# A change to a kernel

A Trainium2 kernel in raw Bass. Each change is traced through the code before it is run; then its result is given, and at the end why.

## The inputs

From the reference program:

~~~python
D_MODEL = 1024
BATCH = 1
SEQ = 512
DEPTH = 2
N_A_LAYERS = DEPTH // 2
N_B_LAYERS = DEPTH - N_A_LAYERS
PLE_DIM = 256
NORM_EPS = 1e-6
DN_HEADS = 8
DN_DK = 128
DN_DV = 128
DN_CONV = 4
DN_CHUNK = 64
DN_QK = DN_HEADS * DN_DK
DN_V = DN_HEADS * DN_DV
DN_IN = 2 * DN_QK + 2 * DN_V + 2 * DN_HEADS
DIL_CONFIGS = ((128, 1), (512, 4), (2048, 16))
N_ATT_GROUPS = len(DIL_CONFIGS)
HEAD_DIM = 128
Q_PER_GROUP = 4
KV_PER_GROUP = 2
Q_REP = Q_PER_GROUP // KV_PER_GROUP
ATT_BLOCK = 128
ALIBI_MAX = 8.0
Q_WIDTH = N_ATT_GROUPS * Q_PER_GROUP * HEAD_DIM
KV_WIDTH = N_ATT_GROUPS * 2 * KV_PER_GROUP * HEAD_DIM
ATT_OUT = Q_PER_GROUP * HEAD_DIM
MOE_GROUPS = 4
MOE_EXPERTS_PER_GROUP = 8
MOE_EXPERTS = MOE_GROUPS * MOE_EXPERTS_PER_GROUP
MOE_TOPK = 2
MOE_HIDDEN = 512
MOE_BLOCK = 128
kernel_name = 'yoco_deltanet_dilated_hmoe'
~~~

The reference program's inputs, by name, type and shape:

~~~text
x: float32 [1, 512, 1024]
p: float32 [2, 1, 512, 256]
a_norm: float32 [1, 1024]
a_w_in: float32 [1, 1024, 4112]
a_conv: float32 [1, 4, 3072]
a_A_log: float32 [1, 8]
a_dt_bias: float32 [1, 8]
a_o_norm: float32 [1, 128]
a_w_out: float32 [1, 1024, 1024]
kv_norm: float32 [1024]
w_kv: float32 [1024, 1536]
k_norm: float32 [3, 128]
b_norm: float32 [1, 1024]
b_w_q: float32 [1, 1024, 1536]
b_q_norm: float32 [1, 3, 128]
b_w_out: float32 [1, 512, 1024]
ffn_norm: float32 [2, 1024]
w_router_group: float32 [2, 1024, 4]
b_router_group: float32 [2, 4]
w_router_expert: float32 [2, 1024, 32]
b_router_expert: float32 [2, 32]
w1: float32 [2, 32, 1024, 512]
w3: float32 [2, 32, 1024, 512]
w2: float32 [2, 32, 512, 1024]
ple_norm: float32 [2, 1024]
w_ple_gate: float32 [2, 1024, 1024]
w_ple_proj: float32 [2, 256, 1024]
~~~

## The kernel

This version passes the check below. Parts that the changes do not touch are left out, as marked.

~~~python
from contextlib import ExitStack
import concourse.bass as bass
from concourse import mybir
import numpy as np
F32 = mybir.dt.float32
BF16 = mybir.dt.bfloat16
I32 = mybir.dt.int32
ACT = mybir.ActivationFunctionType
ALU = mybir.AluOpType
AX = mybir.AxisListType
P = 128
D = 1024
SEQ = 512
NT = SEQ // P
DC = D // P
HALF = 512
# ... lines 17 to 19 left out
CONV = 4
QKV = 3 * HEADS * DK
GROUPS, QPG, KVPG, HD = 3, 4, 2, 128
DILS, WINDOW = (1, 4, 16), 128
MG, ME = 4, 8
EXPERTS = MG * ME
PAIRS = EXPERTS // 2
FF = 512
FC = FF // P
SLOTS = 64
BIG = 1e30
# ... lines 31 to 33 left out
def wait(eng, sem, value):
    if isinstance(value, int) and value <= 0:
        return
    eng.wait_ge(sem, value)
class Chain:
    def __init__(self, eng, sem, start=0):
        self.eng, self.sem, self.n, self.start = eng, sem, 0, start
    def link(self, ins):
        self.n += 1
        ins.then_inc(self.sem, 1)
        self.eng.wait_ge(self.sem, self.start + self.n)
class Ring:
# ... lines 46 to 48 left out
    def load(self, sp, slot, dst, src):
        if self.free[slot]:
            sp.wait_ge(*self.free[slot])
        sp.dma_start(dst, src).then_inc(self.landed[slot], 16)
    def arrived(self, pe, slot, i=0):
        pe.wait_ge(self.landed[slot], (self.takes[slot] + 1 + i) * 16)
    def taken(self, slot, sem, value):
        self.takes[slot] += 1
        self.free[slot] = (sem, value)
# ... lines 58 to 65 left out
PIECES, SLOTS_IN_RING = 6, 10
TURN = 5
GATE = 0
LOGITS, ODD = MG + EXPERTS, 64
# ... lines 70 to 77 left out
def load_expert_pair(k, layer, pair, load):
    for m, (w, chunks) in enumerate(((k.w1, DC), (k.w3, DC), (k.w2, FC))):
        src = w[layer].rearrange("(q e) (p c) n -> q p e (c n)", e=2, c=chunks)
        for half in range(2):
            load(2 * m + half,
                 src[bass.ds(pair, 1), :, :, half * 2048:(half + 1) * 2048].rearrange("q p e x -> (q p) e x"))
def of_both(memory):
    return memory.rearrange("p (e x) -> p e x", e=2)
def prefetch_experts(sp, k, layer, slots=range(RING)):
    def load(m, src):
        if m in slots:
            k.R.load(sp, m, of_both(slot_memory(k, m)), src)
    load_expert_pair(k, layer, 0, load)
def prefetch_second(sp, k, layer, m, dead):
    def load(piece, src):
        if piece == m:
            sp.dma_start(of_both(slot_memory(k, piece_slot(1, m)[0])), src).then_inc(k.landed_more[m], 16)
    sp.wait_ge(*dead)
    load_expert_pair(k, layer, 1, load)
# ... lines 97 to 105 stand in the diff
        k.sem(f"{tag}_{name}") for name in
        ("ss", "ss_odd", "var", "std", "rstd", "xn", "xn_odd", "turned", "xnT", "xnT_odd"))
    return s
def norm_chunk(pe, s, c):
    pe.wait_ge(s.xnT_odd if c % 2 else s.xnT, c // 2 + 1)
def norm_scalar(act, k, s, gain, fresh=True, meanwhile=None, banks=DC):
# ... lines 112 to 115 left out
    for c in range(1, DC, 2):
        act.wait_ge(s.turned, c + 1)
        act.activation(k.xnT[:, c, :], k.bank[c % banks][:, :], ACT.Copy, scale=gain[:, c:c + 1]).then_inc(s.xnT_odd, 1)
def norm_scalar_rows(act, k, s, arrived=None, tiles=range(0, NT, 2)):
# ... lines 120 to 126 left out
    for t in range(1, NT, 2):
        act.activation(k.xn[:, t, :], k.H[:, t, :], ACT.Copy, scale=k.rstd[:, t:t + 1]).then_inc(s.xn_odd, 1)
def load_sqrt_table(act, k):
    act.activation(k.scrap[:, :], k.eps, ACT.Sqrt)
def norm_vector(dve, k, s, gain, fresh=True, banks=DC):
    if fresh:
        norm_vector_rows(dve, k, s)
    for c in range(0, DC, 2):
        dve.wait_ge(s.turned, c + 1)
        dve.tensor_scalar(k.xnT[:, c, :], k.bank[c % banks][:, :], gain[:, c:c + 1], None,
                          ALU.mult).then_inc(s.xnT, 1)
def norm_vector_rows(dve, k, s, arrived=None, tiles=range(1, NT, 2)):
# ... lines 139 to 145 left out
    dve.tensor_scalar(k.var[:, :], k.ss[:, :], 1.0 / D, EPS, ALU.mult, ALU.add).then_inc(s.var, 1)
# ... lines 147 to 156 left out
def variance(dve, k, s, by_scalar, by_vector):
    dve.wait_ge(s.ss_odd, by_vector)
    dve.wait_ge(s.ss, by_scalar)
    dve.tensor_scalar(k.var[:, :], k.ss[:, :], 1.0 / D, EPS, ALU.mult, ALU.add).then_inc(s.var, 1)
# ... lines 161 to 166 left out
def raw_chunk_scalar(act, k, s, c, gain, banks):
    act.wait_ge(s.turned, c + 1)
    act.activation(k.xnT[:, c, :], k.bank[c % banks][:, :], ACT.Copy, scale=gain[:, c:c + 1]).then_inc(s.xnT_odd, 1)
def raw_chunk_vector(dve, k, s, c, gain, banks):
    dve.wait_ge(s.turned, c + 1)
    dve.tensor_scalar(k.xnT[:, c, :], k.bank[c % banks][:, :], gain[:, c:c + 1], None, ALU.mult).then_inc(s.xnT, 1)
def turn_residual(pe, k, s, banks):
    for c in range(DC):
        if c >= banks:
            norm_chunk(pe, s, c - banks)
        for t in range(NT):
            last = pe.transpose(k.bank[c % banks][:, t * P:(t + 1) * P], k.H[:, t, c::DC], k.ident)
        last.then_inc(s.turned, 1)
# ... lines 180 to 189 left out
def gate_semaphores(k):
    g = norm_semaphores(k, "dg")
    g.x = [(k.sem(f"dg_x{t}"), 16) for t in range(NT)]
    (g.early, g.late, g.cb, g.ab, g.eb, g.shifted, g.es, g.ln, g.eA, g.glog, g.sums, g.eG, g.diff, g.steps,
     g.acts) = (
        k.sem(f"dg_{name}") for name in
# ... lines 196 to 198 left out
def gates_tensor(pe, k, g):
    pe.wait_ge(g.early, k.n_early)
# ... lines 201 to 208 left out
def gates_sums(pe, k, g):
# ... lines 210 to 212 left out
    pe.matmul(k.bank[3][:, NT * HEADS:2 * NT * HEADS], k.ones, glog, start=True, stop=True).then_inc(g.sums, 1)
def gates_scalar(act, k, g):
    norm_scalar_rows(act, k, g, g.x)
    act.wait_ge(g.early, k.n_early)
    norm_scalar(act, k, g, k.g_a, fresh=False)
    act.activation(k.consts_b[:, 0, :], k.ones, ACT.Copy).then_inc(g.cb, 1)
    act.activation(k.consts_b[:, 1, :], k.before, ACT.Copy).then_inc(g.cb, 1)
# ... lines 220 to 226 left out
    act.wait_ge(g.sums, 1)
# ... lines 228 to 233 left out
def gates_vector(dve, k, g):
    norm_vector_rows(dve, k, g, g.x)
    dve.wait_ge(g.early, k.n_early)
# ... lines 237 to 265 left out
FIRST_LEVEL = BLOCK.bit_length() - 1
# ... lines 267 to 269 left out
def load_half_head(k, h, what):
    half = k.R.flat(what).rearrange("p (b x) -> p b x", b=2)[:, h % 2, :]
    return half, k.w_heads[h, what]
def delta_semaphores(k):
    s = Net()
    (s.proj_qk, s.proj_vz, s.conv, s.conv_v, s.cstep, s.sil, s.sil_v, s.sil_z, s.sq, s.ssq, s.grow, s.gB,
     s.clip, s.ln, s.rn, s.qkn, s.grams, s.turned, s.dec, s.eg, s.kt, s.L, s.A, s.qg, s.vstep, s.zeroed,
     s.exported, s.blocks, s.init, s.inv, s.flipped, s.returned, s.C, s.tok, s.v_turned, s.X, s.Xs, s.Y, s.Vs,
     s.Z, s.Ts, s.W, s.nW, s.u, s.us, s.dS, s.St, s.o, s.osq, s.oss, s.ln_o, s.rn_o, s.og_step, s.og) = (
         k.sem(f"dn_{name}") for name in
# ... lines 280 to 284 left out
    s.qk_landed = [k.sem(f"dn_qk_landed{i}") for i in range(2)]
    s.vz_landed = [k.sem(f"dn_vz_landed{i}") for i in range(2)]
    s.inverse = [k.sem(f"dn_inverse{i}") for i in range(2)]
    return s
def invert_blocks(pool, k, s, g):
    part = slice(64 * g, 64 * (g + 1))
    L = k.Lb[part, :].rearrange("p (i j) -> p i j", i=BLOCK)
    T = k.Tb[part, :].rearrange("p (i j) -> p i j", i=BLOCK)
# ... lines 293 to 307 left out
def delta(k, loads, following):
    g = gate_semaphores(k)
    done, added = k.sem("dn_done"), k.sem("dn_added")
    s = delta_semaphores(k)
    R = k.R
    bank = k.bank
# ... lines 314 to 319 left out
    with nc_block(k) as block:
        @block.tensor
        def _(pe):
# ... lines 323 to 397 left out
            def recur(h, rest):
                T, V = k.T[:, h % 2, :, :], k.V[:, h % 2, :, :]
# ... lines 400 to 485 left out
        def _(dve):
            def conv(x, out, at, arrived, stepped, finished):
# ... lines 488 to 491 left out
                for n in range(1, CONV):
                    dve.wait_ge(s.cstep, stepped + n)
                    ins = dve.scalar_tensor_tensor(out[:, n:], x[:, 0:SEQ - n], tap(CONV - 1 - n), out[:, n:],
# ... lines 495 to 558 left out
            def recur(h):
                T, V = k.T[:, h % 2, :, :], k.V[:, h % 2, :, :]
                for l in range(JOINS):
# ... lines 562 to 567 left out
                    else:
                        dve.wait_ge(s.Z, h + 1)
                        even = blocks(T, FIRST_LEVEL, 0)
# ... lines 571 to 574 left out
                    odd = blocks(V, FIRST_LEVEL + l, 1)
# ... lines 576 to 608 left out
        def _(act):
# ... lines 610 to 673 left out
        def _(pool):
# ... lines 675 to 680 left out
        def _(sp):
            per = P // BLOCK
            def weights(h, what):
# ... lines 684 to 686 left out
                dst, src = load_half_head(k, h, what)
# ... lines 688 to 714 left out
            def w_out(n):
                sp.wait_ge(*((s.proj_qk, 2 * HEADS) if n == 0 else (s.proj_vz, 2 * HEADS)))
                sp.dma_start(R.flat(n).rearrange("p (h n) -> p h n", h=HEADS),
                             k.w_out[:, :, n * HALF:(n + 1) * HALF]).then_inc(R.landed[n], 16)
# ... lines 719 to 747 left out
def feature_semaphores(k, tag):
    s = norm_semaphores(k, tag)
    (s.proj, s.sq, s.sums, s.ln, s.rn, s.out, s.scaled, s.vproj, s.v, s.xh, s.xh_odd, s.xq) = (
        k.sem(f"{tag}_{name}") for name in
        ("proj", "sq", "sums", "ln", "rn", "out", "scaled", "vproj", "v", "xh", "xh_odd", "xq"))
    return s
def attend_semaphores(k):
    s = Net()
    (s.S, s.biased, s.peak, s.exp, s.inv, s.prob, s.turned, s.PTa, s.PTb, s.O, s.out, s.dist, s.w_out, s.done,
     s.added) = (
        k.sem(f"at_{name}") for name in
# ... lines 759 to 761 left out
def square(act, k, s, n, bank):
    act.wait_ge(s.proj, n + 1)
    if n >= 2:
        act.wait_ge(s.sums, n - 1)
    act.activation(k.sqr[:, n % 2, :], bank[:, :], ACT.Square).then_inc(s.sq, 1)
def root(act, k, s, n, bank):
    act.wait_ge(s.sums, n + 1)
# ... lines 769 to 781 left out
        out, bank, rnorm = in_residues(out), residues(bank[:, :]), residues(rnorm)
    else:
        bank = bank[:, :]
    dve.scalar_tensor_tensor(out, bank, gain, rnorm, ALU.mult, ALU.mult).then_inc(s.out, 1)
class Keys:
# ... lines 787 to 791 left out
    def units(self):
        return [(0, d) for d in range(NT)] + [(1, d) for d in range(NT)]
    def tensor(self, pe):
        k, s, bank = self.k, self.s, self.k.bank
        norm_tensor(pe, k, s)
        def sums(j):
# ... lines 798 to 800 left out
            pe.matmul(bank[4 + j % 2][:, :], k.ones, k.sqr[:, j % 2, :], start=True, stop=True).then_inc(s.sums, 1)
# ... lines 802 to 827 left out
    def scalar(self, act):
        k, s, bank = self.k, self.s, self.k.bank
        norm_scalar_rows(act, k, s)
        for c in range(1, DC, 2):
            act.wait_ge(s.turned, c + 1)
            act.activation(k.xhT[:, c, :], bank[c][:, :], ACT.Copy).then_inc(s.xh_odd, 1)
            act.wait_ge(s.xh_odd, c // 2 + 1)
            act.activation(k.xnT[:, c, :], k.xhT[:, c, :], ACT.Copy, scale=k.g_kv[:, c:c + 1]).then_inc(s.xnT_odd, 1)
# ... lines 836 to 840 left out
        act.wait_ge(s.xnT, DC // 2)
        for c in range(DC):
            act.activation(k.xhT[:, c, :], k.xhT[:, c, :], ACT.Copy, scale=k.g_b[:, c:c + 1]).then_inc(s.xq, 1)
    def vector(self, dve):
        k, s, bank = self.k, self.s, self.k.bank
        norm_vector_rows(dve, k, s)
        for c in range(0, DC, 2):
# ... lines 848 to 850 left out
            dve.tensor_scalar(k.xnT[:, c, :], k.xhT[:, c, :], k.g_kv[:, c:c + 1], None, ALU.mult).then_inc(s.xnT, 1)
# ... lines 852 to 861 left out
def attention(k, load_out, following):
    kv, q, s = feature_semaphores(k, "kf"), feature_semaphores(k, "qf"), attend_semaphores(k)
    keys = Keys(k, kv)
    bank, R = k.bank, k.R
# ... lines 866 to 879 left out
    with nc_block(k) as block:
        @block.tensor
        def _(pe):
            def sums(n):
                pe.wait_ge(q.sq, n + 1)
                wait(pe, q.ln, n)
                pe.matmul(bank[SUMS][:, :], k.ones, k.sqr[:, n % 2, :], start=True, stop=True).then_inc(q.sums, 1)
# ... lines 887 to 904 left out
            def output(out, u, chunks, first, last):
                t, n = place(u)
                w = R.flat(3).rearrange("p (h n) -> p h n", h=QPG)
                for c in chunks:
                    ins = pe.matmul(out[:, :], k.aoT[:, c, t * P:(t + 1) * P], w[:, c, n * HALF:(n + 1) * HALF],
                                    start=(c == first), stop=(c == last), skip_group_check=True)
                    if c == last:
                        ins.then_inc(s.done, 1)
# ... lines 913 to 947 left out
            for b in range(-2, NB):
# ... lines 949 to 955 left out
                else:
# ... lines 957 to 960 left out
                    if unit >= 2:
                        pe.wait_ge(s.added, unit - 1)
# ... lines 963 to 973 left out
            for u in range(2 * NT):
                if u in (3, 4):
                    pe.wait_ge(s.added, 2 * NT - 4 + u)
# ... lines 977 to 983 left out
        def _(dve):
# ... lines 985 to 1009 left out
            def add(out_bank, u, times):
# ... lines 1011 to 1013 left out
                if times > 2 * NT:
                    dve.wait_ge(s.added, u + 1)
                dve.tensor_tensor(out, out, out_bank[:, :], ALU.add).then_inc(s.added, 1)
# ... lines 1017 to 1039 left out
        def _(act):
# ... lines 1041 to 1050 left out
            for b in range(-2, NB):
                if b >= 0:
                    act.wait_ge(s.turned, b + 1)
                    wait(act, s.O, b)
                    act.activation(k.PTa, bank[TURNED][:, :], ACT.Copy).then_inc(s.PTa, 1)
# ... lines 1056 to 1059 left out
                if b >= 0:
                    act.wait_ge(s.O, b + 1)
                    act.activation(k.aoT[:, blocks[b][0], blocks[b][1]::4], bank[OUT][:, 0:P],
                                   ACT.Copy).then_inc(s.out, 1)
# ... lines 1064 to 1067 left out
        def _(sp):
            sp.wait_ge(kv.vproj, 2 * NT)
            load_out(sp, s.w_out, R.landed[5])
            following(sp, (s.biased, 2 * NB), (s.out, NB))
# ... lines 1072 to 1082 stand in the diff
        norm_chunk(pe, s, c)
# ... lines 1084 to 1095 stand in the diff
        for u in range(t):
            pe.matmul(out, k.ones_b, k.M[:, u, :], start=(u == 0), stop=False)
        pe.matmul(out, k.before_b, k.M[:, t, :], start=(t == 0), stop=True)
    out = k.bank[1][:, NT * EXPERTS:(NT + 1) * EXPERTS]
# ... lines 1100 to 1105 stand in the diff
        squares_scalar(act, k, s, t)
        raw_chunk_scalar(act, k, s, t + 1, gain, DC)
    deviation(act, k, s)
    for c in range(5, DC, 2):
        raw_chunk_scalar(act, k, s, c, gain, DC)
    act.wait_ge(s.rstd, 1)
    for t in range(1, NT, 2):
        act.activation(k.xn[:, t, :], k.H[:, t, :], ACT.Copy, scale=k.rstd[:, t:t + 1]).then_inc(s.xn_odd, 1)
    act.wait_ge(s.sums, 1)
    act.wait_ge(s.cleared, 1)
# ... lines 1116 to 1123 stand in the diff
    for t in range(1, NT, 2):
        squares_vector(dve, k, s, t)
        raw_chunk_vector(dve, k, s, t - 1, gain, DC)
    variance(dve, k, s, NT // 2, NT // 2)
    raw_chunk_vector(dve, k, s, 4, gain, DC)
    inverse_deviation(dve, k, s)
    raw_chunk_vector(dve, k, s, 6, gain, DC)
# ... lines 1131 to 1133 left out
    dve.wait_ge(s.sums, 1)
    odd = slice(ODD, ODD + LOGITS)
    dve.tensor_copy(k.by_expert[odd, :], k.bank[1][odd, :]).then_inc(s.odd, 1)
    ch = s.chain = Chain(dve, s.steps)
    places = k.place.rearrange("p (t s) -> p t s", t=NT)
    dve.tensor_copy(k.aux[:, :, :, 0:2], bcast(places, 2, PAIRS)).then_inc(s.places, 1)
# ... lines 1140 to 1172 left out
def route_pool(pool, k, s):
    pool.memset(k.by_expert[32:ODD, :], 0.0).then_inc(s.cleared, 1)
    pool.wait_ge(s.cleared, 1)
    pool.tensor_tensor(k.both[:, :], k.ident[:, 0:LOGITS], k.ident[:, ODD:ODD + LOGITS], ALU.add).then_inc(s.both, 1)
    pool.memset(k.xg[:, :], 0.0).then_inc(s.blank, 1)
def weigh_tokens(dve, k, s):
# ... lines 1179 to 1188 left out
    parts = k.aux[:, :, :, 2:8].rearrange("p t q (e s) -> p t q e s", e=2)
# ... lines 1190 to 1193 left out
    dve.tensor_tensor(parts[:, :, :, :, 2], weights, parts[:, :, :, :, 1], ALU.subtract).then_inc(s.parts, 1)
def count_passes(dve, k, s, layer):
# ... lines 1196 to 1200 left out
    dve.tensor_scalar(k.extra[:, layer:layer + 1], k.most_i[:, :], SLOTS.bit_length() - 1,
                      None, ALU.logical_shift_right).then_inc(s.extra, 1)
# ... lines 1203 to 1207 left out
def expert_semaphores(k, tag):
    s = Net()
    (s.slots, s.shift, s.ids, s.weighed, s.held, s.index, s.weight, s.weight_now, s.xg, s.xturned, s.xT, s.half0, s.half2,
     s.half4, s.h1, s.h3, s.silu, s.hidden, s.hidden_turned, s.hT, s.yps, s.y, s.hi, s.rest, s.mid, s.low, s.Sb,
     s.spread, s.added, s.fetching) = (
         k.sem(f"{tag}_{name}") for name in
# ... lines 1214 to 1217 left out
def build_slots(dve, k, s, pair, i, alone=False):
# ... lines 1219 to 1228 left out
def identify_tokens(pe, k, s, pair, i, alone=False):
# ... lines 1230 to 1233 left out
        last = pe.matmul(k.bank[4][:, 0:2], k.slot1h[:, t, :],
                         k.aux[:, t, bass.ds(pair, 1), 0:2].rearrange("p q s -> p (q s)"),
                         start=(t == 0), stop=(t == NT - 1))
# ... lines 1237 to 1239 left out
        last = pe.matmul(k.bank[5][:, 0:6], k.slot1h[:, t, :],
                         k.aux[:, t, bass.ds(pair, 1), 2:8].rearrange("p q s -> p (q s)"),
                         start=(t == 0), stop=(t == NT - 1))
    last.then_inc(s.weighed, 1)
def place_slots(dve, k, s, pair, i, alone=False):
# ... lines 1245 to 1251 left out
def weigh_slots(dve, k, s, pair, i):
    dve.wait_ge(s.weighed, i + 1)
    for e in range(2):
        half = slice(e * SLOTS, (e + 1) * SLOTS)
        last = dve.tensor_reduce(k.slot_weight[half, bass.ds(pair, 1)], k.bank[5][half, 3 * e:3 * e + 3], AX.X, ALU.add)
    last.then_inc(s.weight, 1)
def fetch_rows(pool, k, s, layer, i, alone=False):
# ... lines 1259 to 1262 left out
    pool.indirect_dma_start(
        out=k.xg[:, :], out_offset=None, in_=k.rows[layer][:, :],
        in_offset=bass.IndirectOffsetOnAxis(ap=k.index[:, 0:1], axis=0),
        bounds_check=SEQ - 1, oob_is_err=False).then_inc(s.xg, 16)
# ... lines 1267 to 1272 left out
        last = pe.transpose(k.bank[4 + half][:, c * P:(c + 1) * P], k.xg[:, 4 * half + c::DC], k.ident)
    last.then_inc(s.xturned, 1)
def evacuate_rows(dve, k, s, layer, i, half):
    dve.wait_ge(s.xturned, 2 * i + half + 1)
# ... lines 1277 to 1288 left out
def mark_tokens(dve, k, s, pair, i, alone=False):
# ... lines 1290 to 1295 left out
    dve.tensor_scalar(k.Sb[:, :], k.token[:, :], k.held[:, bass.ds(pair, 1)], None, ALU.is_equal).then_inc(s.Sb, 1)
def split_results(dve, k, s, i):
    for n in range(2):
        y, parts = halves_of(k, n)
        dve.wait_ge(s.hi, 2 * i + n + 1)
        dve.tensor_tensor(y, y, parts[0], ALU.subtract).then_inc(s.rest, 1)
    for n in range(2):
        y, parts = halves_of(k, n)
        dve.wait_ge(s.mid, 2 * i + n + 1)
        dve.tensor_tensor(parts[2], y, parts[1], ALU.subtract).then_inc(s.low, 1)
def add_results(dve, k, s, i, js):
    for j in js:
# ... lines 1308 to 1310 left out
        dve.tensor_tensor(out, out, k.bank[6 + j % 2][:, :], ALU.add).then_inc(s.added, 1)
def add_last(dve, k, s, i):
    for m in range(2 * NT):
# ... lines 1314 to 1316 left out
        dve.tensor_tensor(out, out, k.bank[m % 4][:, :], ALU.add).then_inc(s.added, 1)
def spread_last(pe, k, s, i):
    pe.wait_ge(s.Sb, i + 1)
    for m in range(2 * NT):
# ... lines 1321 to 1323 left out
        if m >= 4:
            pe.wait_ge(s.added, 8 * i + m - 3)
# ... lines 1326 to 1328 left out
def spread(pe, k, s, i, js, alone=False):
    for j in js:
# ... lines 1331 to 1334 left out
        if not alone or j >= 2:
            wait(pe, s.added, 8 * i + j - 1)
# ... lines 1337 to 1352 left out
        last = pe.transpose(k.bank[0][:, c * P:(c + 1) * P], k.h[:, c::FC], k.ident)
# ... lines 1354 to 1372 left out
def expert_scalar(act, k, s, i, alone=False):
    before = (lambda sem, value: None) if alone else (lambda sem, value: wait(act, sem, value))
# ... lines 1375 to 1378 left out
    act.activation(k.hT[:, :, :], k.bank[0][:, :].rearrange("p (c n) -> p c n", c=FC), ACT.Copy).then_inc(s.hT, 1)
# ... lines 1380 to 1382 left out
    for n in range(2):
        y, parts = halves_of(k, n)
        act.wait_ge(s.yps, 2 * i + n + 1)
        act.activation(y, k.bank[2 + n][:, :], ACT.Copy, scale=k.weight_now[:, 0:1]).then_inc(s.y, 1)
        act.wait_ge(s.y, 2 * i + n + 1)
        act.activation(parts[0], y, ACT.Copy).then_inc(s.hi, 1)
    for n in range(2):
        y, parts = halves_of(k, n)
        act.wait_ge(s.rest, 2 * i + n + 1)
        act.activation(parts[1], y, ACT.Copy).then_inc(s.mid, 1)
# ... lines 1393 to 1395 left out
def experts_tensor(pe, k, s, r, layer):
    R = k.R
    landed = landed_counts(k, layer)
    def pair(j, q, first=False, last=False):
        i = TURN * j + q
        memory = lambda m: slot_memory(k, piece_slot(q, m)[0])
        def arrived(m):
            slot, time = piece_slot(q, m)
            sem, base = landed[slot]
            pe.wait_ge(sem, j * (16 * TURN * PIECES // SLOTS_IN_RING) + (base + 16 * (time + 1)))
# ... lines 1406 to 1411 left out
        expert_up(pe, k, 0, 1, memory, k.bank[0], s.h1, arrived)
        if first:
            identify_tokens(pe, k, s, i + 1, i + 1)
# ... lines 1415 to 1420 stand in the diff
        if not first:
            spread(pe, k, s, i - 1, (2, 3))
        expert_up(pe, k, 1, 1, memory, k.bank[1], s.h3, arrived)
# ... lines 1424 to 1429 left out
            spread(pe, k, s, i - 1, (6, 7))
        if not last:
            turn_rows(pe, k, s, i + 1, 1)
# ... lines 1433 to 1440 stand in the diff
    for q in range(TURN):
        pair(0, q, first=(q == 0))
    with pe.Fori(1, turns) as j:
        for q in range(TURN):
            pair(j, q)
    pair(turns, 0, last=True)
    for slot in range(RING):
        R.takes[slot] += pieces_in_slot(slot)
        R.free[slot] = ended(s, SLOTS_IN_RING * (pieces_in_slot(slot) - 1) + slot)
def experts_vector(dve, k, s, r, layer):
    def pair(i, first=False, second_last=False, last=False):
# ... lines 1452 to 1478 left out
    pair(0, first=True)
# ... lines 1480 to 1488 left out
def experts_fetch(pool, k, s, r, layer):
    pool.wait_ge(r.stored, 16 * NT)
    pool.wait_ge(r.blank, 1)
# ... lines 1492 to 1494 left out
def ended(s, n):
    i, m = n // PIECES, n % PIECES
    return s.frees[m], (i + 1) * (2 if m == PIECES - 1 else 1)
def experts_loads(sp, k, s, r, layer):
    landed = [sem for sem, _ in landed_counts(k, layer)]
    def load_of(j, q, pieces=range(PIECES)):
        def load(m, src):
# ... lines 1502 to 1504 left out
            n = PIECES * q + m
            if j is not None and n >= SLOTS_IN_RING:
                sem, count = ended(s, n - SLOTS_IN_RING)
                sp.wait_ge(sem, j * (TURN * (2 if sem is s.yps else 1)) + count)
            elif j is not None:
                sem, count = ended(s, TURN * PIECES + n - SLOTS_IN_RING)
                sp.wait_ge(sem, (j - 1) * (TURN * (2 if sem is s.yps else 1)) + count)
            elif n >= SLOTS_IN_RING:
                sp.wait_ge(*ended(s, n - SLOTS_IN_RING))
# ... lines 1514 to 1523 stand in the diff
    with sp.Fori(1, PAIRS // TURN) as j:
        for q in range(TURN):
            load_expert_pair(k, layer, TURN * j + q, load_of(j, q))
    load_expert_pair(k, layer, PAIRS - 1, load_of(PAIRS // TURN, 0))
def more_semaphores(k, layer):
    s = expert_semaphores(k, f"my{layer}")
    s.landed, s.done, s.reloaded = (k.sem(f"my{layer}_{name}") for name in ("landed", "done", "reloaded"))
    return s
def more_experts(eng, k, s, r, layer, body, first=None, then=None):
    eng.wait_ge(r.extra, 1)
    extra = eng.value_load(k.extra[0:1, layer:layer + 1], min_val=0, max_val=SEQ // SLOTS - 1)
    with eng.If(extra > 0):
        if first:
            first()
        with eng.Fori(0, extra) as p:
            with eng.Fori(0, PAIRS) as pair:
                i = p * PAIRS + pair
                eng.wait_ge(s.done, i + 1)
                body(i, pair)
        if then:
            eng.wait_ge(s.done, extra * PAIRS + 1)
            then()
def more_tensor(pe, k, s, i, pair):
    identify_tokens(pe, k, s, pair, i, alone=True)
    identify_weights(pe, k, s, pair, i)
    turn_rows(pe, k, s, i, 0)
    turn_rows(pe, k, s, i, 1)
    pe.wait_ge(s.landed, (i + 1) * (16 * RING))
    pe.wait_ge(s.xT, 2 * i + 2)
    memory = lambda m: slot_memory(k, m)
    expert_up(pe, k, 0, 0, memory, k.bank[0], s.half0, None)
    expert_up(pe, k, 0, 1, memory, k.bank[0], s.h1, None)
    expert_up(pe, k, 1, 0, memory, k.bank[1], s.half2, None)
    expert_up(pe, k, 1, 1, memory, k.bank[1], s.h3, None)
    expert_turn(pe, k, s, i)
    expert_down(pe, k, s, i, memory, None, alone=True)
    spread(pe, k, s, i, range(NT), alone=True)
    spread(pe, k, s, i, range(NT, 2 * NT), alone=True)
def more_vector(dve, k, s, layer, i, pair):
    build_slots(dve, k, s, pair, i, alone=True)
    place_slots(dve, k, s, pair, i, alone=True)
    weigh_slots(dve, k, s, pair, i)
    evacuate_rows(dve, k, s, layer, i, 0)
    evacuate_rows(dve, k, s, layer, i, 1)
    mark_tokens(dve, k, s, pair, i, alone=True)
    hidden(dve, k, s, i)
    split_results(dve, k, s, i)
    add_results(dve, k, s, i, range(2 * NT))
    dve.wait_ge(s.shift, i + 1)
    dve.wait_ge(s.added, 8 * i + 8)
# ... lines 1574 to 1595 stand in the diff
        else:
            R.arrived(pe, GATE)
# ... lines 1598 to 1641 stand in the diff
    s.frees = (s.half0, s.h1, s.half2, s.h3, s.half4, s.yps)
    settled = [(s.added, 8 * (PAIRS - 1) + 2 * (t + 1)) for t in range(NT)]
    by_scalar, by_vector = (0, 1, 2), (3,)
    with nc_block(k) as block:
        @block.tensor
        def _(pe):
# ... lines 1648 to 1665 stand in the diff
            route_vector(dve, k, r, layer)
            experts_vector(dve, k, s, r, layer)
            dve.wait_ge(s.added, 8 * PAIRS)
            dve.sem_inc(m.done, 1)
            more_experts(dve, k, m, r, layer, lambda i, pair: more_vector(dve, k, m, layer, i, pair))
            dve.sem_inc(e.settled, 1)
# ... lines 1672 to 1677 left out
        def _(act):
            route_scalar(act, k, r, layer)
            experts_scalar(act, k, s)
            more_experts(act, k, m, r, layer, lambda i, pair: expert_scalar(act, k, m, i, alone=True),
                         then=lambda: act.activation(k.h[:, 0:1], k.eps, ACT.Sqrt))
            load_sqrt_table(act, k)
            for t in by_scalar:
                act.wait_ge(*settled[t])
# ... lines 1686 to 1689 left out
        def _(pool):
            route_pool(pool, k, r)
            experts_fetch(pool, k, s, r, layer)
            more_experts(pool, k, m, r, layer, lambda i, pair: fetch_rows(pool, k, m, layer, i, alone=True))
        @block.sync
        def _(sp):
# ... lines 1696 to 1706 stand in the diff
                         first=lambda: sp.wait_ge(*s.gate_landed),
                         then=lambda: sp.dma_start(*gate(k, layer, 1)).then_inc(m.reloaded, 16))
            if following:
                following(sp)
            else:
                for t in range(NT):
                    sp.wait_ge(e.sum, NT + t + 1)
# ... lines 1714 to 1717 left out
def host_distances():
    j = np.arange(P)
    dist = (4 * j[:, None] - np.arange(-3, SEQ)[None, :]).astype(np.float32)
    parts = [np.where((dist >= 0) & (dist <= WINDOW), dist, BIG)]
# ... lines 1722 to 1724 left out
    return np.concatenate(parts, axis=1).astype(np.float32)
# ... lines 1726 to 1742 left out
    return np.ascontiguousarray(np.broadcast_to(np.arange(SEQ, dtype=np.float32)[None, :] - ABSENT, (P, SEQ)))
# ... lines 1744 to 1748 left out
def build(nc, t, out):
    with ExitStack() as ctx:
# ... lines 1751 to 1753 left out
        def sb(name, shape, dt=F32):
            names.append(name)
            return scope[-1].enter_context(nc.sbuf_tensor(f"{name}_{len(names)}", shape, dt))
        names = []
        k.sems = []
        def sem(name):
            k.sems.append(nc.alloc_semaphore(name=name))
            return k.sems[-1]
        k.sem = sem
        k.bank = [ctx.enter_context(nc.psum_tensor(f"bank{i}", [P, HALF], F32)) for i in range(8)]
        k.w1, k.w3, k.w2, k.w_heads, k.p_t = (t[name] for name in ("w1", "w3", "w2", "w_heads", "p_t"))
        k.w_gate, k.w_proj, k.tokens = t["w_ple_gate"], t["w_ple_proj"], t["tokens"]
        k.out_t = out[0].rearrange("(t p) d -> p t d", p=P)
        k.ring = sb("ring", [P, RING, 4096])
        k.H = sb("H", [P, NT, D])
# ... lines 1769 to 1776 stand in the diff
        k.consts = sb("consts", [P, sum(n for _, n in CONSTS)])
        k.consts_b = sb("consts_b", [P, 2, P], BF16)
        ends = np.cumsum([n for _, n in CONSTS])
        k.ident, k.ones, k.iota, k.first, k.eps, k.place = (
            k.consts[:, int(end) - n:int(end)] for (_, n), end in zip(CONSTS, ends))
# ... lines 1782 to 1789 left out
        k.g_ple = sb("g_ple", [P, 2, DC])
        (k.ss, k.var, k.std, k.rstd) = (
            sb(name, [P, NT]) for name in
            ("ss", "var", "std", "rstd"))
        k.w_router = sb("w_router", [P, 2, DC, MG + EXPERTS])
# ... lines 1795 to 1800 stand in the diff
        def end_phase():
            nc.clear_and_free_semaphores(k.sems[kept:])
            nc.all_engine_barrier()
            del k.sems[kept:]
# ... lines 1805 to 1810 left out
        with phase():
# ... lines 1812 to 1822 left out
            early = [
# ... lines 1824 to 1844 left out
            def loads(sp, g, weights):
# ... lines 1846 to 1848 left out
                for dst, src in early:
                    sp.dma_start(dst, src).then_inc(g.early, 16)
                weights(0, 0)
                weights(1, 0)
                for dst, src in late:
                    sp.dma_start(dst, src).then_inc(g.late, 16)
# ... lines 1855 to 1862 left out
            k.vz = sb("vz", [P, 2, 2, SEQ])
            k.rnorm = sb("rnorm", [P, 3, SEQ])
# ... lines 1865 to 1869 left out
            by_head = shared[:, 0:11 * SEQ]
            part = lambda at, n: by_head[:, at * SEQ:(at + n) * SEQ]
# ... lines 1872 to 1874 left out
            k.cv = by_head[:, 6 * SEQ:9 * SEQ].rearrange("p (j n) -> p j n", j=3)
            k.dif, k.glogB = (four(part(at, 1)) for at in (9, 10))
            k.eGrow = k.rnorm[:, 2, :]
            k.C = part(4, 2).rearrange("p (l t n) -> p l t n", l=JOINS, t=NT)
# ... lines 1879 to 1884 stand in the diff
                prefetch_experts(sp, k, 0, (0, 1))
            delta(k, loads, prefetch_first)
            end_phase()
        def load_kv(sp):
            for w, slot in ((t["w_kv"], 3), (t["b_w_q"][0], 0)):
                for g in range(GROUPS):
                    k.R.load(sp, slot + g, k.R.flat(slot + g).rearrange("p (c n) -> p c n", c=DC),
                             w.rearrange("(p c) n -> p c n", c=DC)[:, :, g * HALF:(g + 1) * HALF])
        for layer in range(2):
            with phase():
# ... lines 1895 to 1898 left out
                k.y = sb("y", [P, D])
# ... lines 1900 to 1917 left out
                k.sg = sb("sg", [P, 2, HALF])
# ... lines 1919 to 1921 left out
                k.yp = sb("yp", [P, 2, D], BF16)
# ... lines 1923 to 1926 left out
            with phase():
                k.kT = k.ring3[:, 0, 0:3072].rearrange("p (h n) -> p h n", h=GROUPS * KVPG)
                k.V = k.ring3[:, 1, 0:3072].rearrange("p (g t n) -> p g t n", g=GROUPS, t=NT)
                k.qT = sb("qT", [P, GROUPS * QPG, SEQ])
                k.sqr = k.ring3[:, 0, 3072:].rearrange("p (j n) -> p j n", j=2)
                k.rnorm = k.ring3[:, 1, 3072:].rearrange("p (j n) -> p j n", j=2)
# ... lines 1933 to 1938 left out
                k.aoT = k.ring2[:, 0, 0:QPG * SEQ].rearrange("p (h n) -> p h n", h=QPG)
                k.PTa = k.ring2[:, 0, 4096 - SEQ:]
                k.sc = k.ring2[:, 0, QPG * SEQ:QPG * SEQ + 2 * NSCORE].rearrange("p (b n) -> p b n", b=2)
                def load_out(sp, w_out, dist):
                    sp.dma_start(k.dist, t["dist"]).then_inc(dist, 16)
# ... lines 1944 to 1949 stand in the diff
                    prefetch_second(sp, k, 1, 3, no_values)
                    prefetch_experts(sp, k, 1, (3,))
                attention(k, load_out, prefetch)
            end_phase()
_INS = ["x", "kv_norm", "w_kv", "b_norm", "b_w_q", "b_w_out", "a_norm", "a_A_log", "a_dt_bias", "a_o_norm",
        "a_w_out", "ffn_norm", "w1", "w3", "w2", "ple_norm", "w_ple_gate", "w_ple_proj"]
def kernel(**inputs):
    import numpy as _np
# ... lines 1958 to 1964 stand in the diff
    heads = w_in[:, :4 * HEADS * DK].reshape(P, DC, 4, HEADS, DK)
    data["w_heads"] = _np.ascontiguousarray(
# ... lines 1967 to 1987 left out
~~~

## The check

Each version is built for the chip and then run in the instruction-level simulator with its race detector on. The run must end, and the outputs must be finite and agree with the reference within bounds. A version can fail by a data race, a semaphore race, a deadlock, NaN or inf, wrong values, a read of memory that it has not written, or a refusal by the build. The simulator fills memory that was never written with NaN and refuses most reads of bytes that still belong to an earlier tile.

## Change 1, to the kernel above

~~~diff
--- before.py
+++ after.py
@@ -97,9 +97,9 @@
 def gate(k, layer, half):
     w = (k.ring3[:, 0, :], k.R.flat(GATE))[half].rearrange("p (c n) -> p c n", c=DC)
     return w, k.w_gate[layer].rearrange("(p c) n -> p c n", c=DC)[:, :, half * HALF:(half + 1) * HALF]
-def embedded(k, layer):
-    return [(k.pT[:, :, :], k.p_t[layer].rearrange("(p c) n -> p c n", c=2)),
-            (k.w_p, k.w_proj[layer].rearrange("(p c) n -> p (c n)", c=2))]
+def load_embedding(sp, k, layer):
+    sp.dma_start(k.pT[:, :, :], k.p_t[layer].rearrange("(p c) n -> p c n", c=2)).then_inc(k.p_landed, 16)
+    sp.dma_start(k.w_p, k.w_proj[layer].rearrange("(p c) n -> p (c n)", c=2)).then_inc(k.p_landed, 16)
 def norm_semaphores(k, tag):
     s = Net()
     (s.ss, s.ss_odd, s.var, s.std, s.rstd, s.xn, s.xn_odd, s.turned, s.xnT, s.xnT_odd) = (
@@ -1072,11 +1072,44 @@
 def route_semaphores(k, layer):
     s = norm_semaphores(k, f"rt{layer}")
     (s.stored, s.tokens, s.logits, s.gdiff, s.gexp, s.ediff, s.eexp, s.chosen, s.ranks, s.most, s.steps, s.places,
-     s.parts, s.extra, s.sums, s.cleared, s.both, s.even, s.odd, s.blank) = (
+     s.parts, s.extra, s.sums, s.cleared, s.both, s.even, s.odd, s.blank, s.product, s.staged, s.kept, s.kept_odd) = (
         k.sem(f"rt{layer}_{name}") for name in
         ("stored", "tokens", "logits", "gdiff", "gexp", "ediff", "eexp", "chosen", "ranks", "most", "steps", "places",
-         "parts", "extra", "sums", "cleared", "both", "even", "odd", "blank"))
+         "parts", "extra", "sums", "cleared", "both", "even", "odd", "blank", "product", "staged", "kept", "kept_odd"))
     return s
+UNITS = 2 * NT
+def unit_of(j):
+    return j % NT, j // NT
+def staging(k, j):
+    return k.yp[:, j % 2, :].bitcast(F32)
+def project_embedding(pe, k, s, halves):
+    w = k.w_p.rearrange("p (c n) -> p c n", c=2)
+    for half in halves:
+        j, c = half // 2, half % 2
+        t, n = unit_of(j)
+        if half == 0:
+            pe.wait_ge(k.p_landed, 16 * 2 * (s.layer + 1))
+        if c == 0 and j >= 2:
+            pe.wait_ge(s.staged, j - 1)
+        ins = pe.matmul(k.bank[6 + j % 2][:, :], k.pT[:, c, t * P:(t + 1) * P], w[:, c, n * HALF:(n + 1) * HALF],
+                        start=(c == 0), stop=(c == 1))
+        if c == 1:
+            ins.then_inc(s.product, 1)
+def stage_embedding(act, k, s, units):
+    for j in units:
+        act.wait_ge(s.product, j + 1)
+        if j >= 2:
+            act.wait_ge(s.kept_odd if j % 2 else s.kept, 16 * (j // 2))
+        act.activation(staging(k, j), k.bank[6 + j % 2][:, :], ACT.Copy).then_inc(s.staged, 1)
+def keep_embedding(sp, k, s, units):
+    for j in units:
+        t, n = unit_of(j)
+        sp.wait_ge(s.staged, j + 1)
+        sp.dma_start(k.products[s.layer][:, t, n * HALF:(n + 1) * HALF], staging(k, j)).then_inc(
+            s.kept_odd if j % 2 else s.kept, 16)
+def kept_embedding(eng, s):
+    eng.wait_ge(s.kept, 16 * (UNITS // 2))
+    eng.wait_ge(s.kept_odd, 16 * (UNITS // 2))
 def route_tensor(pe, k, s, layer):
     turn_residual(pe, k, s, DC)
     for c in range(DC):
@@ -1084,12 +1117,14 @@
         last = pe.matmul(k.bank[c % 2][c % 2 * ODD:c % 2 * ODD + LOGITS, :], k.w_router[:, layer, c, :], k.xnT[:, c, :],
                          start=(c < 2), stop=(c >= DC - 2), skip_group_check=True)
     last.then_inc(s.sums, 1)
+    project_embedding(pe, k, s, range(0, 1))
     pe.wait_ge(s.both, 1)
     pe.wait_ge(s.even, 1)
     pe.wait_ge(s.odd, 1)
     for t in range(NT):
         pe.matmul(k.bank[2 + t][:, 0:LOGITS], k.by_expert[0:ODD + LOGITS, t * P:(t + 1) * P], k.both[0:ODD + LOGITS, :],
                   start=True, stop=True).then_inc(s.logits, 1)
+    project_embedding(pe, k, s, range(1, 7))
     pe.wait_ge(s.chosen, 1)
     for t in range(NT):
         out = k.bank[1][:, t * EXPERTS:(t + 1) * EXPERTS]
@@ -1100,6 +1135,7 @@
     for u in range(NT):
         last = pe.matmul(out, k.ones_b, k.M[:, u, :], start=(u == 0), stop=(u == NT - 1))
     last.then_inc(s.ranks, 1)
+    project_embedding(pe, k, s, range(7, 8))
 def route_scalar(act, k, s, layer):
     gain = k.g_ffn[:, layer, :]
     for t in range(0, NT, 2):
@@ -1116,8 +1152,11 @@
     act.activation(k.by_expert[0:LOGITS, :], k.bank[0][0:LOGITS, :], ACT.Copy).then_inc(s.even, 1)
     act.wait_ge(s.gdiff, 1)
     act.activation(k.ge[:, :, :], k.gd[:, :, :], ACT.Exp).then_inc(s.gexp, 1)
+    stage_embedding(act, k, s, range(0, 3))
     act.wait_ge(s.ediff, 1)
     act.activation(k.e2[:, :], k.ed[:, :], ACT.Exp).then_inc(s.eexp, 1)
+    stage_embedding(act, k, s, range(3, UNITS))
+    kept_embedding(act, s)
 def route_vector(dve, k, s, layer):
     lg, el, eq = k.lg, k.el, k.eq
     gain = k.g_ffn[:, layer, :]
@@ -1415,6 +1454,7 @@
             identify_weights(pe, k, s, i + 1, i + 1)
         if first:
             pe.wait_ge(r.extra, 1)
+            pe.wait_ge(r.staged, UNITS)
         else:
             spread(pe, k, s, i - 1, (0, 1))
         expert_up(pe, k, 1, 0, memory, k.bank[1], s.half2, arrived)
@@ -1433,8 +1473,10 @@
         expert_down(pe, k, s, i, memory, arrived)
     pe.wait_ge(r.places, 1)
     identify_tokens(pe, k, s, 0, 0)
+    project_embedding(pe, k, r, range(8, 13))
     pe.wait_ge(r.parts, 1)
     identify_weights(pe, k, s, 0, 0)
+    project_embedding(pe, k, r, range(13, 2 * UNITS))
     turn_rows(pe, k, s, 0, 0)
     turn_rows(pe, k, s, 0, 1)
     turns = PAIRS // TURN
@@ -1514,10 +1556,12 @@
             sp.dma_start(of_both(slot_memory(k, slot)), src).then_inc(landed[slot], 16)
         return load
     store_rows(sp, k, r, layer)
+    keep_embedding(sp, k, r, range(0, UNITS - 2))
     sp.wait_ge(r.stored, 16 * NT)
     sp.wait_ge(r.logits, 1)
     sp.wait_ge(s.xg, 16)
     load_expert_pair(k, layer, 1, load_of(None, 1, (0, 1)))
+    keep_embedding(sp, k, r, range(UNITS - 2, UNITS))
     load_expert_pair(k, layer, 1, load_of(None, 1, (4, 5)))
     for q in range(2, TURN):
         load_expert_pair(k, layer, q, load_of(None, q))
@@ -1574,22 +1618,13 @@
     dve.sem_inc(s.done, 1)
 def embed_semaphores(k, layer):
     s = norm_semaphores(k, f"pe{layer}")
-    (s.gate, s.sig, s.prod, s.sum, s.p, s.early, s.gates, s.settled) = (
-        k.sem(f"pe{layer}_{name}") for name in ("gate", "sig", "prod", "sum", "p", "early", "gates", "settled"))
+    (s.gate, s.sig, s.prod, s.sum, s.p, s.gates, s.settled) = (
+        k.sem(f"pe{layer}_{name}") for name in ("gate", "sig", "prod", "sum", "p", "gates", "settled"))
     return s
-def from_p(pe, k, j):
-    n, t = j // NT, j % NT
-    w = k.w_p.rearrange("p (c n) -> p c n", c=2)
-    for c in range(2):
-        last = pe.matmul(k.bank[4 + j % 4][:, :], k.pT[:, c, t * P:(t + 1) * P],
-                         w[:, c, n * HALF:(n + 1) * HALF], start=(c == 0), stop=(c == 1))
-    return last
 def embed_tensor(pe, k, s):
     R = k.R
     pe.wait_ge(s.settled, 1)
-    turn_residual(pe, k, s, 4)
-    norm_chunk(pe, s, DC - 4)
-    norm_chunk(pe, s, DC - 3)
+    turn_residual(pe, k, s, DC)
     for n in range(2):
         if n == 0:
             pe.wait_ge(s.gates, 16)
@@ -1598,44 +1633,40 @@
         w = (k.ring3[:, 0, :], R.flat(GATE))[n].rearrange("p (c n) -> p c n", c=DC)
         for t in range(NT):
             j = n * NT + t
-            if j >= 4:
-                pe.wait_ge(s.prod, j - 3)
             for c in range(DC):
-                if j < 4 and c == 0:
-                    norm_chunk(pe, s, (DC - 4 + j) % DC)
                 if j == 0:
                     norm_chunk(pe, s, c)
-                last = pe.matmul(k.bank[j % 4][:, :], k.xnT[:, c, t * P:(t + 1) * P], w[:, c, :],
+                last = pe.matmul(k.bank[j][:, :], k.xnT[:, c, t * P:(t + 1) * P], w[:, c, :],
                                  start=(c == 0), stop=(c == DC - 1))
-            if j >= 4:
-                last = from_p(pe, k, j)
             last.then_inc(s.gate, 1)
     R.taken(GATE, s.gate, 2 * NT)
 def embed_scalar(act, k, s, layer):
     for c in range(1, DC, 2):
-        raw_chunk_scalar(act, k, s, c, k.g_ple[:, layer, :], 4)
+        raw_chunk_scalar(act, k, s, c, k.g_ple[:, layer, :], DC)
     act.wait_ge(s.rstd, 1)
     for j in range(2 * NT):
         act.wait_ge(s.gate, j + 1)
         if j >= 2:
             act.wait_ge(s.sum, j - 1)
-        act.activation(k.sg[:, j % 2, :], k.bank[j % 4][:, :], ACT.Sigmoid,
+        act.activation(k.sg[:, j % 2, :], k.bank[j][:, :], ACT.Sigmoid,
                        scale=k.rstd[:, j % NT:j % NT + 1]).then_inc(s.sig, 1)
     if layer == 0:
         load_sqrt_table(act, k)
 def embed_vector(dve, k, s, layer):
     for c in range(0, DC, 2):
-        raw_chunk_vector(dve, k, s, c, k.g_ple[:, layer, :], 4)
+        raw_chunk_vector(dve, k, s, c, k.g_ple[:, layer, :], DC)
+    dve.wait_ge(s.p, 16)
     for j in range(2 * NT):
         n, t = j // NT, j % NT
         dve.wait_ge(s.sig, j + 1)
-        dve.tensor_tensor(k.sg[:, j % 2, :], k.sg[:, j % 2, :], k.bank[4 + j % 4][:, :],
+        dve.tensor_tensor(k.sg[:, j % 2, :], k.sg[:, j % 2, :], k.product[:, t, n * HALF:(n + 1) * HALF],
                           ALU.mult).then_inc(s.prod, 1)
         dve.wait_ge(s.prod, j + 1)
         out = k.H[:, t, n * HALF:(n + 1) * HALF]
         dve.tensor_tensor(out, out, k.sg[:, j % 2, :], ALU.add).then_inc(s.sum, 1)
 def feed_forward(k, layer, following):
     r = route_semaphores(k, layer)
+    r.layer = layer
     s = expert_semaphores(k, f"mx{layer}")
     m = more_semaphores(k, layer)
     e = embed_semaphores(k, layer)
@@ -1648,18 +1679,9 @@
             route_tensor(pe, k, r, layer)
             experts_tensor(pe, k, s, r, layer)
             s.gate_landed = (k.R.landed[GATE], (k.R.takes[GATE] + 1) * 16)
-            pe.wait_ge(e.p, 16 * 2)
-            from_p(pe, k, 0)
-            from_p(pe, k, 1)
             spread_last(pe, k, s, PAIRS - 1)
-            pe.wait_ge(s.added, 8 * (PAIRS - 1))
-            from_p(pe, k, 2)
-            from_p(pe, k, 3).then_inc(e.early, 1)
-            def again():
-                pe.wait_ge(m.reloaded, 16)
-                for j in range(4):
-                    from_p(pe, k, j)
-            more_experts(pe, k, m, r, layer, lambda i, pair: more_tensor(pe, k, m, i, pair), then=again)
+            more_experts(pe, k, m, r, layer, lambda i, pair: more_tensor(pe, k, m, i, pair),
+                         then=lambda: pe.wait_ge(m.reloaded, 16))
             embed_tensor(pe, k, e)
         @block.vector
         def _(dve):
@@ -1696,11 +1718,11 @@
             def more(slot, src):
                 sp.dma_start(of_both(slot_memory(k, slot)), src).then_inc(m.landed, 16)
             experts_loads(sp, k, s, r, layer)
-            sp.wait_ge(*ended(s, PAIRS * PIECES - 7))
-            for dst, src in embedded(k, layer):
-                sp.dma_start(dst, src).then_inc(e.p, 16)
             sp.wait_ge(*ended(s, PAIRS * PIECES - 8))
             sp.dma_start(*gate(k, layer, 0)).then_inc(e.gates, 16)
+            sp.wait_ge(*ended(s, PAIRS * PIECES - 7))
+            kept_embedding(sp, r)
+            sp.dma_start(k.product, k.products[layer]).then_inc(e.p, 16)
             sp.wait_ge(*ended(s, (PAIRS - 1) * PIECES + GATE))
             sp.dma_start(*gate(k, layer, 1)).then_inc(k.R.landed[GATE], 16)
             more_experts(sp, k, m, r, layer, lambda i, pair: load_expert_pair(k, layer, pair, more),
@@ -1769,8 +1791,11 @@
         k.ring2 = sb("ring2", [P, 2, 4096])
         k.ring3 = sb("ring3", [P, 2, 4096])
         shared = k.ring3.rearrange("p a n -> p (a n)")
-        k.w_p = k.ring3[:, 1, 0:2048]
-        k.pT = k.ring3[:, 1, 2048:2048 + 2 * SEQ].rearrange("p (c n) -> p c n", c=2)
+        embedding = sb("embedding", [P, 3072])
+        k.w_p = embedding[:, 0:2048]
+        k.pT = embedding[:, 2048:].rearrange("p (c n) -> p c n", c=2)
+        k.product = k.ring3[:, 1, :].rearrange("p (t d) -> p t d", t=NT)
+        k.products = [nc.dram_tensor(f"products{layer}", (P, NT, D), F32, kind="Internal").ap() for layer in range(2)]
         k.xnT = k.ring2[:, 0, :].rearrange("p (c n) -> p c n", c=DC)
         k.xn = k.ring2[:, 1, :].rearrange("p (t d) -> p t d", t=NT)
         k.rows = [nc.dram_tensor(f"rows{layer}", (SEQ, D), F32, kind="Internal").ap() for layer in range(2)]
@@ -1795,6 +1820,7 @@
         k.b_router = sb("b_router", [P, 2, MG + EXPERTS])
         k.extra = sb("extra", [P, 2], I32)
         k.s_out = k.sem("stored")
+        k.p_landed = k.sem("p_landed")
         k.R = Ring(k.ring, [k.sem(f"landed{i}") for i in range(RING)])
         k.landed_more = [k.sem(f"landed_more{i}") for i in range(SLOTS_IN_RING - RING)]
         kept = len(k.sems)
@@ -1879,6 +1905,7 @@
             k.kb, k.kd, k.X, k.vb, k.us = (four(part(at, 1)) for at in (9, 10, 0, 1, 2))
             k.nWT, k.osq, k.og = (part(at, 1) for at in (3, 6, 7))
             def prefetch_first(sp, dead):
+                load_embedding(sp, k, 0)
                 prefetch_experts(sp, k, 0, (2, 3, 4, 5))
                 for m in (2, 3):
                     prefetch_second(sp, k, 0, m, dead)
@@ -1944,6 +1971,7 @@
                     sp.dma_start(k.R.flat(3).rearrange("p (h n) -> p h n", h=QPG),
                                  t["b_w_out"][0].rearrange("(h p) n -> p h n", p=P)).then_inc(w_out, 16)
                 def prefetch(sp, no_keys, no_values):
+                    load_embedding(sp, k, 1)
                     for slots in ((4,), (0, 1, 2), (5,)):
                         prefetch_experts(sp, k, 1, slots)
                     prefetch_second(sp, k, 1, 2, no_keys)
@@ -1958,7 +1986,7 @@
     import concourse.bacc as _bacc
     from concourse import mybir as _mybir
     from concourse.bass_utils import run_bass_kernel_spmd as _run
-    nc = _bacc.Bacc("TRN2", target_bir_lowering=False, num_devices=1)
+    nc = _bacc.Bacc("TRN2", target_bir_lowering=False, num_devices=1, dynamic_dma_scratch_size=2048)
     data = {name: _np.ascontiguousarray(inputs[name]) for name in _INS}
     data["p_t"] = _np.ascontiguousarray(_np.asarray(inputs["p"])[:, 0].transpose(0, 2, 1))
     w_in = _np.asarray(inputs["a_w_in"])[0]
~~~

### Trace

1. The diff, hunk by hunk.
 - `load_embedding`: two DMAs (`k.pT`, `k.w_p`), each +16 on the new kept semaphore `k.p_landed`.
 - `route_semaphores`: adds `product`, `staged`, `kept`, `kept_odd`. Helpers: `project_embedding` (banks 6, 7), `stage_embedding` (bank to `k.yp` as F32), `keep_embedding` (DMA to DRAM `products`), `kept_embedding`.
 - `route_tensor`: halves 0, 1..6, 7. `experts_tensor`: 8..12, 13..15, plus a `r.staged` wait in pair 0.
 - `route_scalar`: units 0..2, 3..7, then `kept_embedding`.
 - `experts_loads`: units 0..5, then 6..7.
 - Embedding phase: `from_p`, `early` and `again` removed; eight banks; DVE multiplies by SBUF `k.product`.
 - `feed_forward` sync: gate half after `ended(88)`, product read after `ended(89)`.
 - Memory: `embedding` [P, 3072], `k.product` on `ring3[:, 1]`, two DRAM tensors, DMA scratch set to 2048.
 - `prefetch_first` and `prefetch` issue the load.

2. `p_landed`. Layer 0 issues two DMAs, total 32; the wait is `16 * 2 * (s.layer + 1)` = 32. Layer 1 adds 32 and waits 64. Each is the full sum, so early +1s of one DMA cannot stand in for the other. The semaphore is made before `kept = len(k.sems)`, and `del k.sems[kept:]` and the clear skip it, so the value carries over. Layer 1's load is issued in the attention phase, after layer 0's readers and a phase end. `r.layer = layer` is set right after `r` is made.

3. Banks 6 and 7 at the first use. `turn_residual(pe, k, s, DC)` fills all eight banks. Does half 0 overwrite bank 6 before DVE reads chunk 6? The router loop calls `norm_chunk(pe, s, c)` for every c, so `xnT` ≥ 4 and `xnT_odd` ≥ 4 precede half 0, and both are raised by the reading instructions. Router sums are in banks 0, 1; logits in 2..5; ranks in 1; identify in 4, 5. The group opened by half 0 stays alone in bank 6 until half 1.

4. Trips of the unit loop. j=0: halves 0, 1 give product 1. j=1: halves 2, 3 give 2. Half 4 (j=2) waits `staged` ≥ 1, the read of bank 6 by unit 0. Half 6 waits 2, half 8 waits 3, half 14 (j=7) waits 6. Each count is the unit that used the same bank two earlier. Every half 0..15 occurs exactly once.

5. Staging. `k.yp[:, j % 2, :]` is 1024 bf16, 2048 bytes, which is 512 F32: the shape of the bank and of the DMA slice. Unit 2 waits `kept` ≥ 16, unit 3 `kept_odd` ≥ 16, unit 6 `kept` ≥ 48, unit 7 `kept_odd` ≥ 48. Can two DMAs in flight share one semaphore, which the Trainium skill's DMA page warns about? DMA 2 is issued after `staged` ≥ 3, and stage 2 follows the full landing of DMA 0; so each parity has one in flight. That closes it.

6. `yp` is reused by the expert results. ACT ends `route_scalar` with `kept` and `kept_odd` ≥ 64, before `experts_scalar`. A DVE write into `parts[2]` follows `s.mid`, raised later by ACT. Whether another routing view aliases `yp` lies in left-out lines; the printed declaration is its own `sb`.

7. Is there a cycle among PE, ACT, SP and DVE? ACT blocks at unit 2 on product 3 and `kept` 16. PE issues half 5 after the logits, needing only `staged` 1; SP issues DMA 0 after `store_rows`, which needs the normalised rows; the odd ones are printed before the `s.sums` wait, the even ones are left out. Then ACT takes `ediff`, gives `eexp`, DVE reaches `chosen`, PE makes ranks and half 7. Stage 3 asks for product 4, which is half 7: available. Stage 4 needs half 9, behind `places` and `identify_tokens(0, 0)`; those are fed by DVE, which already has `eexp`.

8. SP stays in units 0..5 until `staged` ≥ 6, needing half 11 in range(8, 13). Half 10 needs `staged` 4 and half 12 needs 5; both come from stages 3 and 4, whose DMAs 1 and 2 SP has issued. Nothing there needs the later `xg`. Pool waits `stored`, already issued by SP. SP then waits `xg` ≥ 16, from the pool once DVE has made the index. `load_of(None, 1, (0, 1))` has n = 6, 7, below 10, so no freed-slot wait. Units 6, 7 need stages 6, 7: products 7, 8 (halves 13, 15), issued before `turn_rows`, and DMAs 4, 5, issued. Only after that do pieces 10, 11 wait on `half0` and `h1` of pair 0.

9. PE in pair 0 waits `r.staged` 8. Stage 7 needs product 8, earlier in PE order, so no cycle. The first `spread` into banks 6, 7 is in pair 1, hence after ACT's last read of them. ACT's final wait needs DMAs 6 and 7, which SP issues without needing pair 0's results.

10. `k.product` occupies `ring3[:, 1]`. There are 96 pieces and ten slots; the piece before the read is 96 − 7 = 89, slot 9, last used there, since 99 is absent. Slot 8's last is piece 88 and gates `ring3[:, 0]`. The passing code used the same two conditions for the same two areas, with the order swapped; each wait still precedes its own DMA. `more` loads slots 0..5 only. The DRAM read follows `kept_embedding(sp, r)`, full counts, so the writes have landed. `e.p` receives one DMA, 16, and DVE waits 16.

11. Eight banks in the embedding. Do late readers of banks 4..7 remain when `turn_residual` starts? PE waits `e.settled`, raised after DVE waits `s.added` ≥ 8·PAIRS, covering bank 6, 7 and 0..3 adds; banks 4, 5 rows were evacuated before `xT`, which PE awaited. The weights read from bank 5 feed ACT's scaled results and so the adds. On the extra path `more_vector` ends on `shift` and `added`. Then gate j=0 writes bank 0 after `norm_chunk` 0 and awaits all eight chunks by its last matmul, so banks 1..7 are drained before j=1. Each j has its own bank, so the dropped `prod` wait guards nothing.

12. Removed names. `e.early` was raised in the deleted code; no printed line waits on it. `again` is replaced by the `reloaded` wait, which still protects the gate half. ACT keeps `sum` ≥ j − 1 for `sg`.

13. Space: 12288 bytes added per partition. The Trainium skill's SBUF page gives 16 KiB for descriptor scratch; 2048 leaves 14336 more, above the growth. The indirect fetch of 128 rows is small per engine, and the rings of 16-byte descriptors hold about 128 in 2048 bytes. How the builder treats this size is not shown.

14. Weighing: the riskiest new access is the `yp` staging and the DRAM round trip; `kept_embedding` on ACT and SP closes both. The bank and slot counts agree. Residual doubt sits in the scratch size and hidden aliases. A pass is forecast.

Verdict before the run: it passes the check (chance of passing: 84 in 100).

### Result

The version passed the check. It also gave the right result on a Trainium2 chip.

## Why change 1 passed

A near version failed with a semaphore race:

~~~text
SemaphoreRace: Activation (I-5606) waits for semaphore $144 rt0_kept >= 16, which can be met by SP (I-5865) (incremented it to 16) and also by SP (I-5867) (incremented it to 32): on hardware the wait may pass after either.
~~~

From that version to this one:

~~~diff
--- before.py
+++ after.py
@@ -1073,8 +1073,8 @@
     s = norm_semaphores(k, f"rt{layer}")
     (s.stored, s.tokens, s.logits, s.gdiff, s.gexp, s.ediff, s.eexp, s.chosen, s.ranks, s.most, s.steps, s.places,
-     s.parts, s.extra, s.sums, s.cleared, s.both, s.even, s.odd, s.blank, s.product, s.staged, s.kept) = (
+     s.parts, s.extra, s.sums, s.cleared, s.both, s.even, s.odd, s.blank, s.product, s.staged, s.kept, s.kept_odd) = (
         k.sem(f"rt{layer}_{name}") for name in
         ("stored", "tokens", "logits", "gdiff", "gexp", "ediff", "eexp", "chosen", "ranks", "most", "steps", "places",
-         "parts", "extra", "sums", "cleared", "both", "even", "odd", "blank", "product", "staged", "kept"))
+         "parts", "extra", "sums", "cleared", "both", "even", "odd", "blank", "product", "staged", "kept", "kept_odd"))
     return s
 UNITS = 2 * NT
@@ -1100,5 +1100,5 @@
         act.wait_ge(s.product, j + 1)
         if j >= 2:
-            act.wait_ge(s.kept, 16 * (j - 1))
+            act.wait_ge(s.kept_odd if j % 2 else s.kept, 16 * (j // 2))
         act.activation(staging(k, j), k.bank[6 + j % 2][:, :], ACT.Copy).then_inc(s.staged, 1)
 def keep_embedding(sp, k, s, units):
@@ -1106,5 +1106,9 @@
         t, n = unit_of(j)
         sp.wait_ge(s.staged, j + 1)
-        sp.dma_start(k.products[s.layer][:, t, n * HALF:(n + 1) * HALF], staging(k, j)).then_inc(s.kept, 16)
+        sp.dma_start(k.products[s.layer][:, t, n * HALF:(n + 1) * HALF], staging(k, j)).then_inc(
+            s.kept_odd if j % 2 else s.kept, 16)
+def kept_embedding(eng, s):
+    eng.wait_ge(s.kept, 16 * (UNITS // 2))
+    eng.wait_ge(s.kept_odd, 16 * (UNITS // 2))
 def route_tensor(pe, k, s, layer):
     turn_residual(pe, k, s, DC)
@@ -1153,5 +1157,5 @@
     act.activation(k.e2[:, :], k.ed[:, :], ACT.Exp).then_inc(s.eexp, 1)
     stage_embedding(act, k, s, range(3, UNITS))
-    act.wait_ge(s.kept, 16 * UNITS)
+    kept_embedding(act, s)
 def route_vector(dve, k, s, layer):
     lg, el, eq = k.lg, k.el, k.eq
@@ -1718,5 +1722,5 @@
             sp.dma_start(*gate(k, layer, 0)).then_inc(e.gates, 16)
             sp.wait_ge(*ended(s, PAIRS * PIECES - 7))
-            sp.wait_ge(r.kept, 16 * UNITS)
+            kept_embedding(sp, r)
             sp.dma_start(k.product, k.products[layer]).then_inc(e.p, 16)
             sp.wait_ge(*ended(s, (PAIRS - 1) * PIECES + GATE))
~~~

The easiest place to break was the two-slot staging in `k.yp`, which ACT refills while SP's stores out of it are still in flight. The near version counted every store on one semaphore. Unit 2 waited `s.kept` >= 16 * (2 - 1) = 16 to know that store 0 had left slot 0. Store 1 needs only `staged` >= 2, so it could be in flight as well. The message says this: Activation's wait on `rt0_kept` >= 16 can be met by SP (I-5865) or SP (I-5867). They are likely stores 0 and 1, as the message prints ids but no units.

The DMA skill page gives the reason. A DMA's increments come from engines that finish separately, so two DMAs on one semaphore can together make 16 before the first has landed. ACT would then overwrite bytes still being read.

Here `s.kept_odd if j % 2 else s.kept`, in both the wait and the store, gives each slot its own semaphore. Store 2 is issued after `staged` >= 3, and stage 2 waits for `kept` >= 16 in full, so each semaphore has one store in flight. `kept_embedding` waits for 64 on both before the read of `products`. The deciding rule is the skill page's, and the message agrees with it.

The trace in hindsight. Step 5 decided it: it raised two DMAs in flight on one semaphore and closed it with one in flight per parity, 16 and 48 recounted correctly. The wait cycles of steps 7 to 9 are settled by the run's end, and the fit of the memory in step 13 by the build. Steps 6 and 7 rested partly on left-out lines (other views of `yp`, the even rows); step 10 took slots 8 and 9 to be the two halves of `ring3`, which `slot_memory`, left out, would show. Step 13 took the 16 KiB of default scratch from the skill page, and the run does not test that figure; that 2048 is enough was a guess, borne out by the pass and the correct chip result.

To carry over. When a change streams DMAs out of alternating staging slots, check that a wait for one particular DMA uses a semaphore on which every increment that the wait does not count is ordered after the wait or after the increments it counts; where DMAs that share a count are not so ordered, the wait must be for their full total.
